# A change to a kernel

A Trainium2 kernel in Tile. Each change is traced through the code before it is run; then its result is given, and at the end why.

## The inputs

From the reference program:

~~~python
D_MODEL = 1024
BATCH = 1
SEQ = 1024
DEPTH = 2
DEC_BATCH = 8
DEC_SEQ = 8
PAST_LEN = 1024
PAGE_SIZE = 128
N_MIXERS = 2
N_ATTN_LAYERS = (DEPTH + 1) // 2
N_RNN_LAYERS = DEPTH // 2
WINDOWS = (128, 512, 2048)
DILATIONS = (1, 4, 16)
N_GROUPS = 3
HEADS_PER_GROUP = 8
HEAD_DIM = 128
N_HEADS = N_GROUPS * HEADS_PER_GROUP
QKV_WIDTH = N_HEADS * HEAD_DIM
ATTN_WIDTH = HEADS_PER_GROUP * HEAD_DIM
Q_BLK = 128
N_BUCKETS = 32
MAX_DISTANCE = 2048
D_RNN = 1280
RNN_BLOCKS = 10
RNN_BLOCK_W = D_RNN // RNN_BLOCKS
CONV_W = 4
LRU_C = 8.0
EPS = 1e-6
NEG = -1e30
kernel_name = 'hybrid_dilated_attn_rglru_step'
_drawn_inputs = setup_inputs
def setup_inputs(seed: int = 0) -> dict:
    key = jax.random.key(seed)
    ks = iter(jax.random.split(key, 40))
    def nrm(shape, scale):
        return jax.random.normal(next(ks), shape, jnp.float32) * scale
    NA, NR = N_ATTN_LAYERS, N_RNN_LAYERS
    in_w = 3 * QKV_WIDTH + ATTN_WIDTH
    u = jax.random.uniform(next(ks), (NR, D_RNN), jnp.float32, 0.9, 0.999)
    a_base = u ** (1.0 / LRU_C)
    lam = jnp.log(a_base) - jnp.log1p(-a_base)
    kv_shape = lambda w: (NA, DEC_BATCH, min(w, PAST_LEN), 2, HEADS_PER_GROUP, HEAD_DIM)
    return {
        'x_prompt': nrm((BATCH, SEQ, D_MODEL), 1.0),
        'x_sample': nrm((DEC_BATCH, DEC_SEQ, D_MODEL), 1.0),
        'cache_kv_w128': nrm(kv_shape(WINDOWS[0]), 1.0),
        'cache_kv_w512': nrm(kv_shape(WINDOWS[1]), 1.0),
        'cache_kv_w2048': nrm(kv_shape(WINDOWS[2]), 1.0),
        'state_rglru_h': nrm((NR, DEC_BATCH, D_RNN), 0.5),
        'state_rglru_conv': nrm((NR, DEC_BATCH, CONV_W - 1, D_RNN), 1.0),
        'attn_norm': 1.0 + nrm((NA, D_MODEL), 0.05),
        'attn_w_in': nrm((NA, D_MODEL, in_w), D_MODEL ** -0.5),
        'attn_q_norm': 1.0 + nrm((NA, HEAD_DIM), 0.05),
        'attn_k_norm': 1.0 + nrm((NA, HEAD_DIM), 0.05),
        'attn_w_out': nrm((NA, ATTN_WIDTH, D_MODEL), ATTN_WIDTH ** -0.5),
        'rel_bias': nrm((N_BUCKETS, N_HEADS), 0.5),
        'rnn_norm': 1.0 + nrm((NR, D_MODEL), 0.05),
        'rnn_w_in': nrm((NR, D_MODEL, 2 * D_RNN), D_MODEL ** -0.5),
        'rnn_conv_w': nrm((NR, CONV_W, D_RNN), CONV_W ** -0.5),
        'rnn_conv_b': nrm((NR, D_RNN), 0.02),
        'rnn_gate_a_w': nrm((NR, RNN_BLOCKS, RNN_BLOCK_W, RNN_BLOCK_W), RNN_BLOCK_W ** -0.5),
        'rnn_gate_a_b': nrm((NR, RNN_BLOCKS, RNN_BLOCK_W), 0.1),
        'rnn_gate_x_w': nrm((NR, RNN_BLOCKS, RNN_BLOCK_W, RNN_BLOCK_W), RNN_BLOCK_W ** -0.5),
        'rnn_gate_x_b': nrm((NR, RNN_BLOCKS, RNN_BLOCK_W), 0.1),
        'rnn_lambda': lam,
        'rnn_w_out': nrm((NR, D_RNN, D_MODEL), D_RNN ** -0.5),
    }
def setup_inputs(seed=0):
    import zlib
    import numpy as np
    out = dict(_drawn_inputs(seed))
    spreads = {}
    factors = {'attn_q_norm': 8.0}
    for name, (base, spread) in spreads.items():
        noise = np.random.default_rng([zlib.crc32(name.encode()), seed]).standard_normal(out[name].shape)
        drawn = base * np.exp(spread * noise) if base else spread * noise
        out[name] = __import__('jax').numpy.asarray(drawn.astype(out[name].dtype))
    for name, factor in factors.items():
        out[name] = (out[name] * factor).astype(out[name].dtype)
    return out
~~~

## The kernel

This version passes the check below. Parts that the changes do not touch are left out, as marked.

~~~python
import contextlib
import math
import numpy as np
import concourse.bass as bass
import concourse.tile as tile
from concourse import mybir
from concourse.masks import make_identity
F32 = mybir.dt.float32
F32R = mybir.dt.float32r
BF16 = mybir.dt.bfloat16
AF = mybir.ActivationFunctionType
OP = mybir.AluOpType
AX = mybir.AxisListType
S, D = 1024, 1024
NB, NT = 8, 8
NS = NB * NT
H, DH = 8, 128
QKV = 3072
DR = 1280
NBK = DR // 128
# ... lines 21 to 28 left out
OW = 130
def t5_bucket(n):
    half = NBUCKETS // 2
    n = np.asarray(n)
    nf = np.maximum(n, 1).astype(np.float32)
    large = half + (np.log(nf / np.float32(half)) / np.float32(math.log(MAXDIST / half))
                    * np.float32(NBUCKETS - half)).astype(np.int32)
    return np.where(n < half, n, np.minimum(large, NBUCKETS - 1))
# ... lines 37 to 43 stand in the diff
ND, WB = 4, 6
HB = 288
QP, QD, VP, VD = 2, 1, 2, 1
KWA, KWB = 'DQDQD', 'PPPPP'
D0P = 1
# ... lines 49 to 56 left out
RATE = 0, 4.5, 4.5, 4
JW = 4
GC = (2, 2), (1.2, 1.2)
WRATE = 3
PVA, PVB = 'PAPAP', 'PDPAP'
ACT_HEADS = (8,9,10,11,12,17,18,19,21,22,23)
class Trunk:
# ... lines 64 to 69 stand in the diff
    def scr(self, name, shape):
        return self.ext[name] if name in self.ext else self.p_dram.tile(shape, F32, name=name)
    def evac(self, out, in_, w=(1, 1)):
        a, b = w
        self._ev += 1
        if self._ev % (a + b) < a:
            self.nc.scalar.copy(out, in_)
        else:
            self.nc.vector.tensor_copy(out, in_)
    def split(self, hi, lo, x):
        self.last_split = self.nc.scalar.copy(hi, x).ins
        self.nc.vector.tensor_tensor(out=lo, in0=x, in1=hi.bitcast(F32), op=OP.subtract)
    def load_w(self, aps, width):
        nc = self.nc
        out = []
        for i in range(0, len(aps), 2):
# ... lines 86 to 91 left out
            hi, lo, r = w[:, 0, :, :width], w[:, 1, :, :width], raw[:, :, :width]
            if self.pool_split:
                if self.pool_split > 1:
                    nc.gpsimd.tensor_copy(hi, r)
                else:
                    nc.scalar.copy(hi, r)
                nc.gpsimd.tensor_tensor(out=lo, in0=r, in1=hi.bitcast(F32), op=OP.subtract)
            else:
                self.split(hi, lo, r)
            out += [(w, 0), (w, 1)]
        return out
    def w_cols(self, src, nk, c0, width):
        return self.load_w([src[k * 128:(k + 1) * 128, c0:c0 + width] for k in range(nk)], width)
    def gemm(self, ps, st_hi, st_lo, ws, width, also=None):
# ... lines 106 to 120 stand in the diff
        if ps is None:
            ps = self.ps_g.tile([128, 512], F32, name="ps_gs", tag="g")[:, :width]
            for k in range(n):
                self.gemm_s1(ps, st, ws, k, width)
        up = pool.tile([64, self.wmax], F32, name="sup", tag=tags[0], bufs=1)
        nc.scalar.copy(up[:, :width], ps[64:128])
        raw = pool.tile([64, self.wmax], F32, name="sraw", tag=tags[1], bufs=1)
        nc.scalar.copy(raw[:, :width], ps[0:64])
        nc.vector.tensor_tensor(out=raw[:, :width], in0=raw[:, :width], in1=up[:, :width], op=OP.add)
        return raw
    def rstd(self, ssq, n, width, pool, np_=128):
        nc = self.nc
        ms = pool.tile([128, 8], F32, name="ms", tag="ms", bufs=2)
        nc.vector.tensor_scalar(ms[:np_, :n], ssq, 1.0 / width, EPS, op0=OP.mult, op1=OP.add)
        rs = pool.tile([128, 8], F32, name="rs", tag="rs", bufs=3)
        nc.gpsimd.tensor_tensor(out=rs[:np_, :n], in0=ms[:np_, :n], in1=self.mhalf[:np_, :n], op=OP.pow)
        return rs
    def normed(self, x, np_, gbc, out, pool):
        nc = self.nc
        ss = pool.tile([128, 1], F32, name="ss1", tag="ss1", bufs=3)
        nc.scalar.activation(out, x, AF.Square, accum_out=ss[:np_])
        rs = self.rstd(ss[:np_], 1, D, pool, np_)
        nc.vector.scalar_tensor_tensor(out, x, rs[:np_, 0:1], gbc[:np_], op0=OP.mult, op1=OP.mult)
    def transposed_split(self, xn, hi, lo, np_=128):
        nc = self.nc
        for kh in range(2):
            pt = self.ps_t.tile([128, 4, 128], F32, name="pt", tag="t")
            for k in range(4):
                c = (4 * kh + k) * 128
                nc.tensor.transpose(pt[:, k, :np_], xn[:np_, c:c + 128], self.ident[:np_, :np_])
            self.split(hi(4 * kh), lo(4 * kh), pt[:, :, :np_])
    def consts(self):
        nc, I = self.nc, self.I
        p = self.p_c
        self.ident = p.tile([128, 128], F32, name="ident")
        make_identity(nc, self.ident)
        self.mhalf = p.tile([128, 8], F32, name="mhalf")
        nc.vector.memset(self.mhalf, -0.5)
        self.kg = p.tile([128, DH], F32, name="kg")
        nc.scalar.dma_start(self.kg, dap(I["attn_k_norm"], 0, [[0, 128], [1, DH]]))
        self.qgs = p.tile([64, DH], F32, name="qgs")
        qgw = I["attn_q_norm"]
        nc.scalar.dma_start(self.qgs, dap(qgw, 0, [[0, 64], [1, DH]]))
        nc.vector.tensor_scalar(self.qgs, self.qgs, DH ** -0.5, None, op0=OP.mult)
        self.qgc = p.tile([128, 1], F32, name="qgc")
        nc.scalar.dma_start(self.qgc, dap(qgw, 0, [[1, 128], [1, 1]]))
        nc.vector.tensor_scalar(self.qgc, self.qgc, DH ** -0.5, None, op0=OP.mult)
    def rel_rows(self, gg):
        nc, I = self.nc, self.I
        for q in ((2, 3) if gg == 2 else (gg,)):
            g = min(q, 2)
            rel = self.p_d.tile([H, NBUCKETS], F32, name="rel", tag="pr", bufs=2)
            nc.scalar.dma_start(rel, dap(I["rel_bias"], g * H, [[1, H], [3 * H, NBUCKETS]]))
            R = self.p_d.tile([H, RL], F32, name="R", tag="kv", bufs=KVB)
            nc.vector.memset(R, NEG)
            st = 2 if q == 3 else 1
            last = 128 // st
            bk = t5_bucket(np.arange(last + 1) * DILS[g])
            j0 = 0
            while j0 <= last:
                j1 = j0
                while j1 < last and bk[j1 + 1] == bk[j0]:
                    j1 += 1
                b, n = int(bk[j0]), j1 - j0 + 1
                nc.gpsimd.tensor_copy(R[:, 255 - st * j1:256 - st * j0:st],
                                      rel[:, b:b + 1] if n == 1 else rel[:, b:b + 1].to_broadcast([H, n]))
                j0 = j1 + 1
            d = self.p_dram.tile([H, RL], F32, name=f"Rd{q}")
            nc.scalar.dma_start(d, R)
            self.R[q] = d
        self.RT[gg] = self.p_dram.tile([H, 128, RL], F32, name=f"Re{gg}")
    def rel_copies(self, g):
        q = 3 if g == 2 else g
        self.nc.scalar.dma_start(self.RT[g], dap(self.R[q], 0, [[RL, H], [0, 128], [1, RL]]))
    def x_view(self, at):
        return self.X[:, 2 * at:2 * at + 16].rearrange("p (k q) s -> p q k s", q=2)
    def reorder(self, g):
        for n, u in enumerate(range(16) if g == 2 else reversed(range(16))):
            eng = REORDER[n % len(REORDER)]
            for b in range(2):
                if g == 2:
                    o = self.X[:, u, 512 * b:512 * b + 512].rearrange("p (r a s) -> p r a s", a=2, s=64)
                    i = self.X[:, u + 2].rearrange("p (a r s e) -> p e r a s", a=2, r=4, e=2)[:, b]
                else:
                    o = self.X[:, u + 2, 512 * b:512 * b + 512].rearrange("p (s i) -> p s i", i=8)
                    i = self.X[:, u].rearrange("p (i s) -> p s i", i=8)[:, 64 * b:64 * b + 64]
                if eng == "A":
                    self.nc.scalar.copy(o, i)
                else:
                    (self.nc.vector if eng == "D" else self.nc.gpsimd).tensor_copy(o, i)
        self.xt = self.x_view(0 if g == 2 else 1)
    def prep_x(self):
        nc, I, tc = self.nc, self.I, self.tc
        self.X = self.p_x.tile([128, 18, S], F32R, name="xt")
        self.xt = self.x_view(1)
        self.xs = self.p_x.tile([128, 8, 128], F32R, name="xs", tag="xs", bufs=1)
        with tc.tile_pool(name="xp", bufs=1, reuse_waits="tile", side="right") as p:
            gbc = p.tile([128, D], F32, name="gbc")
            nc.scalar.dma_start(gbc, dap(I["attn_norm"], 0, [[0, 128], [1, D]]))
            self.consts()
            self.dec_consts()
            for J in range(9):
                if J == JW:
                    self.pool_split = 1
                    self.ws0 = self.head_w(self.order[0], 0)
                np_ = 128 if J < 8 else 64
                x = p.tile([128, D], F32, name="xr", bufs=XB)
                if J < 8:
                    nc.sync.dma_start(x, dap(I["x_prompt"], (512 * (J // 4) + J % 4) * D, [[4 * D, 128], [1, D]]))
                    hi, lo = (self.xt[:, q, :, J * 128:J * 128 + 128] for q in range(2))
                else:
                    nc.sync.dma_start(x[:64], I["x_sample"].rearrange("b t d -> (b t) d"))
                    hi, lo = self.xs[:, :, :64], self.xs[:, :, 64:]
                xn = p.tile([128, D], F32, name="xn", bufs=3)
                self.normed(x[:np_], np_, gbc, xn[:np_], p)
                for f in range(2):
                    pool, tag = ((self.ps_s, "s"), (self.ps_t, "t"), (self.ps_o, "o"), (self.ps_d, "d"))[2 * (J % 2) + f]
# ... lines 238 to 244 stand in the diff
    def xcols(self, i):
        x, sl = self.xt, slice(128 * i, 128 * i + 128)
        return (lambda k: x[:, 0, k, sl]), (lambda k: x[:, 1, k, sl])
    def pair_rows(self, g, j, t, off, rs, width, first=0):
        a, b, c = [(256 * j, 1, 128), (512 * (j // 2) + 2 * (j % 2), 4, 1), (2 * j, 8, 1)][g]
        return dap(t, off + (a - first) * rs, [[b * rs, 128], [c * rs, 2], [1, width]])
    def head_bias(self, g, h):
        b = self.p_a.tile([128, 256], F32, name="bias", tag="bias", bufs=2)
# ... lines 253 to 329 stand in the diff
            if j == 1:
                self.out_in(0)
            if j % 2:
# ... lines 333 to 340 stand in the diff
        n, width = src.shape
        th = self.p_a.tile([128, 512], F32, name="th", tag="xn", bufs=2)[:n, :width]
# ... lines 343 to 407 stand in the diff
                for t in range(2):
                    nc.scalar.activation(xn[:, 0, t], xn[:, 0, t], AF.Copy, scale=rv[:, t, 0:1])
            else:
                nc.vector.tensor_tensor(out=xn[:, 0], in0=xn[:, 0], in1=rv[:, :, 0:1].to_broadcast([128, 2, 128]), op=OP.mult)
            for t in range(2):
                nc.vector.scalar_tensor_tensor(xn[:, 1, t], xn[:, 1, t], rs[:, 2 * t + 1:2 * t + 2], self.kg,
                                               op0=OP.mult, op1=OP.mult)
            if out_rows:
                for y, src in ((0, xn[:, 1]), (1, V[:, 2 * j:2 * j + 2, :128])):
                    if g == 0:
# ... lines 418 to 433 stand in the diff
        p = self.p_a
        raw = self.gemm_s(lambda k: self.xs[:, k, :], ws, 384, p)
        rv = raw.rearrange("p (y d) -> p y d", y=3)
        sq = p.tile([64, 2, 128], F32, name="ssq", tag="sup", bufs=1)
        nc.scalar.activation(sq, rv[:, 0:2], AF.Square)
        ss = p.tile([64, 2], F32, name="sss", tag="sss", bufs=2)
        nc.vector.tensor_reduce(out=ss, in_=sq, axis=AX.X, op=OP.add)
        rs = self.rstd(ss, 2, DH, p, 64)
        for y, gg in ((0, self.qgs), (1, self.kg[:64])):
            nc.vector.scalar_tensor_tensor(rv[:, y], rv[:, y], rs[:64, y:y + 1], gg, op0=OP.mult, op1=OP.mult)
        if g:
            nc.sync.dma_start(dap(self.sd[g], h * 128, [[3072, 64], [1024, 3], [1, 128]]), rv)
        else:
            nc.sync.dma_start(dap(self.q0, h * 1024, [[8192, 8], [128, 8], [1, 128]]), rv[:, 0])
            nc.sync.dma_start(dap(self.sd[g], 1024 + h * 128, [[3072, 64], [1024, 2], [1, 128]]), rv[:, 1:])
        L = CLEN[g]
        for y in range(2):
            nc.sync.dma_start(dap(O[3 + 2 * g], (L - 8) * 2048 + y * 1024 + h * 128,
                                  [[L * 2048, 8], [2048, 8], [1, 128]]), rv[:, 1 + y])
    def gate_cols(self, c0, width):
        nc = self.nc
        p = self.p_a
        ws = self.w_cols(self.I["attn_w_in"][0], 8, 3 * QKV + c0, width)
        for j in range(5):
            if j < 4:
                ps = [self.ps_g.tile([128, 512], F32, name="ps_g", tag="g") for _ in range(2)]
# ... lines 460 to 465 stand in the diff
            for src, dst in parts:
                self.gate_out(src, dst)
    def sample_attention(self):
        for n, *a in DEC:
            self.at = n
            yield 0.0
            yield from self.decode(*a) if a[0] else self.decode0(*a[1:])
    def background(self, n, x):
        self.credit += x
        while self.bg and self.at <= n and self.credit > 0:
            y = next(self.bg, None)
            if y is None:
                self.bg = None
            else:
                self.credit -= y
        if not self.bg or self.at > n:
            self.credit = min(self.credit, 0.0)
    def head_w(self, g, h):
# ... lines 484 to 490 stand in the diff
            for h in range(H):
                n0 = 8 * q + h
                if 8 * q + h in GATES:
                    c0 = 384 * GATES.index(8 * q + h)
                    self.gate_cols(c0, min(384, D - c0))
                ws = self.head_w(g, h) if n0 else self.ws0
                self.on_act = n0 in ACT_HEADS
                if n0 == 0:
                    with self.tc.issue_after(self.last_x):
# ... lines 500 to 505 stand in the diff
                    with self.tc.issue_after(self.last_act):
                        self.rel_copies(self.order[q + 1])
                self.copy(COPY_A.get(n0, 0), self.last_act)
        self.last_heads()
    def dec_consts(self):
# ... lines 511 to 513 left out
        nc.vector.tensor_reduce(out=self.bm, in_=self.ident.rearrange("p (x b) -> p b x", b=8), axis=AX.X, op=OP.add)
        self.ind1 = p.tile([128, 2, 8, 2, 4], F32, name="ind1")
        nc.vector.memset(self.ind1, 0.0)
        v = self.ident.rearrange("p (i r b) -> p b r i", b=8, i=4)
        for tq in range(2):
            nc.vector.tensor_reduce(out=self.ind1[:, tq, :, tq, :], in_=v, axis=AX.X, op=OP.add)
        self.ind2 = p.tile([128, 1, 64], F32, name="ind2")
        nc.vector.tensor_tensor(out=self.ind2[:, 0], in0=self.ident[:, :64], in1=self.ident[:, 64:], op=OP.add)
    def slot(self, g, y, i, tile_, c0, width):
# ... lines 523 to 526 left out
        if g < 2:
            if i == L // 16:
                nc.gpsimd.memset(tile_[64:], 0.0)
                nc.sync.dma_start(tile_[:64], dap(sd, (1 + y) * 1024 + c0, [[3072, 8], [8 * 3072, 8], [1, width]]))
                return
            nc.sync.dma_start(tile_, dap(cache, 16 * i * 2048 + off, [[2048, 16], [L * 2048, 8], [1, width]]))
            return
        if i == 32:
            nc.gpsimd.memset(tile_[64:], 0.0)
            nc.sync.dma_start(tile_[:64], dap(sd, (1 + y) * 1024 + c0, [[3072, 64], [1, width]]))
            return
        for q in range(2):
            r = 32 * i + 16 * q
            nc.sync.dma_start(tile_[64 * q:64 * q + 64], dap(cache, r * 2048 + off, [[L * 2048, 8], [2048, 8], [1, width]]))
    def copy_parts(self):
        for g, n in ((1, 2), (2, 4), (0, 1)):
            L = CLEN[g]
            w = (L - 8) * 2048 // n
            for b in range(0, NB, 2 if g == 0 else 1):
                for i in range(n):
# ... lines 547 to 549 left out
                    yield dap(self.O[3 + 2 * g], o, ap), dap(self.I[CACHES[g]], o + 8 * 2048, ap)
    def copy(self, n, after):
        with self.tc.issue_after(after):
            for _ in range(n):
                part = next(self.parts, None)
                if part:
                    self.nc.scalar.dma_start(*part)
    def dec_all(self, g, lm, C, op, out):
        nc = self.nc
        p = self.p_d
        pt = self.ps_d.tile([128, 512], F32, name="pd", tag="d")
        nc.tensor.transpose(pt[:C, :128], lm, self.ident)
# ... lines 562 to 570 left out
        pt = self.ps_d.tile([128, 512], F32, name="pd", tag="d")
        nc.tensor.transpose(pt[:, :C], ge[:C], self.ident[:C, :C])
        nc.vector.tensor_copy(out, pt[:, :C])
    def dec_softmax(self, *args):
        with self.tc.high_priority():
            self.dec_softmax_(*args)
    def dec_softmax_(self, g, s, TQ, h0, nh, ns):
# ... lines 578 to 588 left out
        nc.vector.tensor_reduce(out=l, in_=sv, axis=AX.X, op=OP.add)
        self.dec_all(g, l, C, OP.add, M[:, 0])
        d = self.ml[g]
        for q in range(2):
            off = q * 512 + h0
            if g == 0:
                nc.sync.dma_start(dap(d, off, [[64, 8], [8, 8], [1, nh]]), M[:8, q].rearrange("p (t h) -> p t h", t=8))
            elif g == 1:
                for tq in range(2):
                    nc.sync.dma_start(dap(d, off + 32 * tq, [[8, 4], [64, 8], [1, nh]]), M[:32, q, tq * nh:tq * nh + nh])
            else:
                nc.sync.dma_start(dap(d, off, [[8, 64], [1, nh]]), M[:64, q])
    def decode0(self, h0, nh):
# ... lines 602 to 608 left out
        for h in range(nh):
            nc.sync.dma_start(bd[:, h], dap(self.R[0], (h0 + h) * RL + 120, [[1, 16], [0, 8], [1, 136]]))
            nc.sync.dma_start(qr[:, h], dap(self.q0, (h0 + h) * 1024, [[8192, 8], [128, 8], [1, 128]]))
        qT = p.tile([128, nh, 64], F32, name="qT", tag="dq", bufs=1)
        pt = self.ps_d.tile([128, 4, 128], F32, name="pdk", tag="d")
        for h in range(nh):
            nc.tensor.transpose(pt[:, h, :64], qr[:, h], self.ident[:64, :64])
        nc.scalar.copy(qT, pt[:, :nh, :64])
        s = p.tile([128, 8, nh, 9], F32, name="ds0", tag="ds0", bufs=NS0)
        yield GQ
        for i0, n in tiles:
            kt = p.tile([128, ns, W], F32, name="kv0", tag="kv", bufs=KVB)
            for i in range(n):
                self.slot(0, 0, i0 + i, kt[:, i], h0 * 128, W)
            kv = kt.rearrange("p i (h d) -> p (i h) d", d=128)
            kT = p.tile([128, 8, 128], F32, name="kT", tag="pr", bufs=2)
            for a in range(0, n * nh, 4):
                b = min(4, n * nh - a)
                pt = self.ps_d.tile([128, 4, 128], F32, name="pdk", tag="d")
                for x in range(b):
                    nc.tensor.transpose(pt[:, x], kv[:, a + x], self.ident)
# ... lines 630 to 644 left out
        po = self.ps_d.tile([128, nh, 64], F32, name="pdo", tag="d")
# ... lines 646 to 661 left out
        pt = self.ps_d.tile([128, 4, 128], F32, name="pdk", tag="d")
# ... lines 663 to 668 left out
    def dtile(self, g, i, shape, tag, a, b):
        b = b if self.p_f is None else 0
        return (self.p_d.tile(shape, F32, name=tag + "1", tag=tag, bufs=a) if i % (a + b) < a else
                self.p_e.tile(shape, F32, name=tag + "2", tag=tag, bufs=b))
# ... lines 673 to 675 left out
    def decode(self, g, h0=0, nh=H):
# ... lines 677 to 680 left out
        N = H // nh
# ... lines 682 to 693 left out
            kt = p.tile(shape, F32, name="kv", tag="kv", bufs=KVB)
# ... lines 695 to 699 left out
                    (nc.vector if way == 'D' else nc.gpsimd).tensor_tensor(out=pr[c], in0=kt[c], in1=q[:, tq, c[2]].unsqueeze(1).to_broadcast(list(pr[c].shape)), op=OP.mult)
# ... lines 701 to 727 left out
            vt = p.tile(shape, F32, name="kv", tag="kv", bufs=KVB)
# ... lines 729 to 757 left out
        with self.tc.high_priority():
            for x0 in range(0, W, 512):
                po = self.ps_d.tile([128, 512], F32, name="pdo", tag="d")
# ... lines 761 to 771 left out
    def merged(self, p, o3, nm, l, np_, sign, out=None):
        nc = self.nc
        n = 4
        nM = p.tile([128, n], F32, name="nM", tag="nM", bufs=2)[:np_]
        nc.vector.tensor_reduce(out=nM, in_=nm.rearrange("p g h -> p h g"), axis=AX.X, op=OP.min if sign < 0 else OP.max)
        c = p.tile([128, 3, n], F32, name="cg", tag="cg", bufs=2)[:np_]
        nMb = nM.unsqueeze(1).to_broadcast([np_, 3, n])
        if sign < 0:
            nc.vector.tensor_tensor(out=c, in0=nMb, in1=nm, op=OP.subtract)
        else:
            nc.vector.tensor_tensor(out=c, in0=nm, in1=nMb, op=OP.subtract)
        nc.scalar.activation(c, c, AF.Exp)
        cl = p.tile([128, 3, n], F32, name="cl", tag="cl", bufs=2)[:np_]
        nc.vector.scalar_tensor_tensor(cl, c, 2.0, l, op0=OP.mult, op1=OP.mult)
        Z = p.tile([128, n], F32, name="Z", tag="Z", bufs=2)[:np_]
        nc.vector.tensor_reduce(out=Z, in_=cl.rearrange("p g h -> p h g"), axis=AX.X, op=OP.add)
        nc.vector.reciprocal(Z, Z)
        nc.vector.tensor_tensor(out=c, in0=c, in1=Z.unsqueeze(1).to_broadcast([np_, 3, n]), op=OP.mult)
        for h in range(n):
            a = o3(0, h)
            nc.vector.tensor_scalar(a, a, c[:, 0, h:h + 1], None, op0=OP.mult)
            for g in (1, 2):
                nc.vector.scalar_tensor_tensor(a if g == 1 or out is None else out[:, h], o3(g, h), c[:, g, h:h + 1], a, op0=OP.mult, op1=OP.add)
# ... lines 795 to 797 left out
        pt = self.ps_t.tile([128, 4, 128], F32, name="pt", tag="t")
# ... lines 799 to 814 left out
    def out_window(self, w, ys, gt, gts=None, yt=None):
# ... lines 816 to 818 left out
        for c0, width in ((0, 384), (384, 384), (768, 256)):
            ws = self.w_cols(I["attn_w_out"][0], 8, c0, width)
            gs = self.ps_o.tile([128, 512], F32, name="ps_gs", tag="o")[:, :width] if w else None
            for j in range(2):
                ps = [self.ps_g.tile([128, 512], F32, name="ps_g", tag="g") for _ in range(2)]
# ... lines 824 to 846 left out
    def sample_merge(self):
        nc = self.nc
        p = self.p_m
        gt, o, sg = self.gts, self.so, self.ssg
# ... lines 851 to 862 left out
    def rnn_in(self, y, m, dst):
        nc = self.nc
        p = self.p_m
        for i in range(y.shape[1]):
            xn = p.tile([128, D], F32, name="y1n", tag="y1n", bufs=2)
            self.normed(y[:m, i], m, self.gbc, xn[:m], p)
            for kh in range(2):
                pt = (self.ps_d, self.ps_t)[kh].tile([128, 4, 128], F32, name="pt", tag="dt"[kh])
# ... lines 871 to 925 left out
    def gemm_t(self, ws, yts):
        nc = self.nc
        ps = self.ps_g.tile([128, 3, 512], F32, name="ps_g3", tag="g")
        n = len(ws)
        for f in range(3):
            for k, (w, i) in enumerate(ws):
                o, hi, lo = (ps[:, 0], yts[0][:, 0, k, :], yts[0][:, 1, k, :]) if f == 0 else (
# ... lines 933 to 937 left out
    def rnn_x(self, c, yts):
        nc, I = self.nc, self.I
        p = self.p_r
        N = S + 88
# ... lines 942 to 965 left out
        th = p.tile([128, 2, N], F32, name="th", tag="th", bufs=1)
# ... lines 967 to 975 left out
        qq, bt = th[:, 0], th[:, 1]
        nc.scalar.activation(a, qq, AF.Exp, scale=self.c2[:, 0, c:c + 1], bias=self.c2[:, 0, c:c + 1])
        nc.scalar.activation(qq, qq, AF.Tanh, scale=self.c2[:, 1, c:c + 1], bias=self.c2[:, 1, c:c + 1])
# ... lines 979 to 981 left out
        nc.vector.scalar_tensor_tensor(bt, bt, 1.0, o, op0=OP.add, op1=OP.mult)
        nc.vector.scalar_tensor_tensor(bt, qq, 0.5, bt, op0=OP.mult, op1=OP.mult)
# ... lines 984 to 1009 left out
    def rnn_layer(self, yts):
# ... lines 1011 to 1014 left out
        self.hl = p.tile([128, NBK, 36], F32, name="hl")
# ... lines 1016 to 1024 left out
        H = []
# ... lines 1026 to 1032 left out
    def rnn_out(self, H):
        nc, I, O = self.nc, self.I, self.O
        p = self.p_r
        width = 256
        for q in range(4):
            c0 = q * width
            self.pool_split = 1 if q == 0 else 0
            ws = self.w_rows(I["rnn_w_out"][0], NBK, c0, width)
# ... lines 1041 to 1067 left out
    def rnn_states(self):
        nc, O = self.nc, self.O
        for m0 in range(0, NBK, 4):
# ... lines 1071 to 1074 left out
            st = self.p_r.tile([36, 512], F32, name="st", tag="a", bufs=1)
# ... lines 1076 to 1081 left out
    def program(self):
        tc, nc, I, O = self.tc, self.nc, self.I, self.O
        P = lambda name, **k: tc.alloc_tile_pool(name=name, reuse_waits="tile", **k)
# ... lines 1085 to 1087 left out
        self.ps_t, self.ps_d, self.ps_g, self.ps_s, self.ps_o = PS("pt", 1), PS("pd", 1), PS("pg", 4), PS("pss", 1), PS("po", 1)
# ... lines 1089 to 1092 left out
        self.p_x = P("x", bufs=1, side="right")
        self.p_d = P("d", bufs=1, side="right")
        self.late, self.R, self.RT, self.sgs = [], {}, {}, {}
        self.Od = [None] + [self.scr(f"Od{g}", [S, H * OW]) for g in (1, 2)]
        self.GTd = self.scr("GTd", [H, 2, DH, S])
        self.gd = self.scr("gd", [S, 1024])
# ... lines 1099 to 1107 left out
        self.p_a = P("a", bufs=2)
        self.p_e = P("e", bufs=1)
# ... lines 1110 to 1130 left out
        self.ps_g = PS("pg3", 2)
# ... lines 1132 to 1147 left out
def kernel(**inputs):
# ... lines 1149 to 1151 left out
    arrays, ins = {}, {}
    for name in _INS:
        a = np.ascontiguousarray(inputs[name])
        arrays[f"in_{name}_dram"] = a
        ins[name] = nc.dram_tensor(f"in_{name}_dram", a.shape, mybir.dt.from_np(a.dtype), kind="ExternalInput").ap()
# ... lines 1157 to 1161 left out
~~~

## The check

Each version is built for the chip and then run in the instruction-level simulator with its race detector on. The run must end, and the outputs must be finite and agree with the reference within bounds. A version can fail by a data race, a semaphore race, a deadlock, NaN or inf, wrong values, a read of memory that it has not written, or a refusal by the build. The simulator fills memory that was never written with NaN and refuses most reads of bytes that still belong to an earlier tile. Tile gives a tile its slot at its first write; tiles of one tag take their slots in the order in which the code first writes them, while other ready work may be reordered; a deadlock over slots is found when the kernel is built.

## Change 1, to the kernel above

~~~diff
--- before.py
+++ after.py
@@ -37,7 +37,7 @@
 def dap(t, off, dims):
     return bass.AP(tensor=t.tensor, offset=t.offset + off, ap=[list(d) for d in dims])
 CACHES = ("cache_kv_w128", "cache_kv_w512", "cache_kv_w2048")
-LAG, MD = 3, 0
+LAGS, LAGS_END = (3, 2, 3, 1, 1, 2), (2, 1, 2, 1, 0, 2)
 GATES = (16, 17)
 XB = 9
 REORDER = "DA"
@@ -64,6 +64,24 @@
     def __init__(self, tc, I, O):
         self.tc, self.nc, self.I, self.O = tc, tc.nc, I, O
         self._ev = 0
+    pe = None
+    def mm(self, op, *a, **k):
+        if self.pe is None:
+            return op(*a, **k)
+        with self.tc.issue_after(self.pe):
+            i = op(*a, **k)
+        self.pe = i.ins
+        return i
+    def later(self, stage, fn):
+        self.todo.append((self.now + self.lags[stage], (1, 0, 2, 3, 4, 5)[stage], len(self.todo), fn))
+    def beat(self):
+        self.now += 1
+        while True:
+            due = sorted(x for x in self.todo if x[0] <= self.now)
+            if not due:
+                break
+            self.todo.remove(due[0])
+            due[0][3]()
     ext = {}
     pool_split = 0
     order = (1, 2, 0)
@@ -106,15 +124,15 @@
         nc = self.nc
         n = len(ws)
         for k, (w, i) in enumerate(ws):
-            nc.tensor.matmul(ps, lhsT=st_hi(k), rhs=w[:, 0, i, :width], start=(k == 0), stop=False)
-            nc.tensor.matmul(ps, lhsT=st_hi(k), rhs=w[:, 1, i, :width], start=False, stop=False)
-            nc.tensor.matmul(ps, lhsT=st_lo(k), rhs=w[:, 0, i, :width], start=False, stop=(k == n - 1))
+            self.mm(nc.tensor.matmul, ps, lhsT=st_hi(k), rhs=w[:, 0, i, :width], start=(k == 0), stop=False)
+            self.mm(nc.tensor.matmul, ps, lhsT=st_hi(k), rhs=w[:, 1, i, :width], start=False, stop=False)
+            self.mm(nc.tensor.matmul, ps, lhsT=st_lo(k), rhs=w[:, 0, i, :width], start=False, stop=(k == n - 1))
             if also:
                 also(k)
     def gemm_s1(self, ps, st, ws, k, width):
         w, i = ws[k]
-        self.nc.tensor.matmul(ps, lhsT=st(k), rhs=w[:, 0, i, :width], start=(k == 0), stop=False)
-        self.nc.tensor.matmul(ps, lhsT=st(k), rhs=w[:, 1, i, :width], start=False, stop=(k == len(ws) - 1))
+        self.mm(self.nc.tensor.matmul, ps, lhsT=st(k), rhs=w[:, 0, i, :width], start=(k == 0), stop=False)
+        self.mm(self.nc.tensor.matmul, ps, lhsT=st(k), rhs=w[:, 1, i, :width], start=False, stop=(k == len(ws) - 1))
     def gemm_s(self, st, ws, width, pool, ps=None, tags=("sup", "sraw")):
         nc = self.nc
         n = len(ws)
@@ -238,7 +256,9 @@
                     pt = pool.tile([128, 4, 128], F32, name="ptx", tag=tag)[:, :, :np_]
                     for k in range(4):
                         c = 512 * f + 128 * k
-                        nc.tensor.transpose(pt[:, k], xn[:np_, c:c + 128], self.ident[:np_, :np_])
+                        i = nc.tensor.transpose(pt[:, k], xn[:np_, c:c + 128], self.ident[:np_, :np_]).ins
+                        if J == 0:
+                            self.last_t = i
                     self.split(hi[:, 4 * f:4 * f + 4], lo[:, 4 * f:4 * f + 4], pt)
                     if J == 7:
                         self.last_x = self.last_split
@@ -253,77 +273,130 @@
         c0 = 0 if g < 2 else 128
         self.nc.sync.dma_start(b[:, c0:], dap(self.RT[g], h * 128 * RL + 127 + c0, [[RL - 1, 128], [1, 256 - c0]]))
         return b
-    def att_pair(self, g, h, j, QT, KT, V, bt, ob):
-        nc = self.nc
-        kbs = []
+    def att_qk(self, P):
+        nc, p = self.nc, self.p_a
+        hd, j, xn = P["head"], P["j"], P["xn"]
+        if j == 0:
+            hd["QT"] = p.tile([128, 8, 128], F32, name="QT", tag="QT", bufs=2)
+            hd["KT"] = p.tile([128, 8, 128], F32, name="KT", tag="KT", bufs=2)
+        pt = self.ps_t.tile([128, 2, 2, 128], F32, name="ptq", tag="t")
+        for y in range(2):
+            for t in range(2):
+                self.mm(nc.tensor.transpose, pt[:, y, t, :], xn[:, y, t, :], self.ident)
+        self.last_act = nc.scalar.activation(hd["QT"][:, 2 * j:2 * j + 2, :], pt[:, 0], AF.Copy, scale=self.qgc).ins
+        if self.on_act:
+            nc.scalar.copy(hd["KT"][:, 2 * j:2 * j + 2, :], pt[:, 1])
+        else:
+            nc.vector.tensor_copy(hd["KT"][:, 2 * j:2 * j + 2, :], pt[:, 1])
+        self.later(1, lambda: self.att_scores(P))
+    def att_scores(self, P):
+        nc, g, h, j, hd = self.nc, P["g"], P["h"], P["j"], P["head"]
+        if g:
+            ob = self.p_e.tile([128, 2, OW], F32, name="o_sb", tag="o_sb", bufs=4)
+        else:
+            if self.p_f is None:
+                self.p_e.release()
+                self.p_f = self.pool("f", bufs=1)
+            f = j // 2
+            if j % 2 == 0:
+                self.own = self.p_f.tile([128, 4, OW], F32, name="own", tag="own", bufs=2)
+                o = self.p_f.tile([128, 2, 4, OW], F32, name="o12", tag="o12", bufs=2)
+                for k in (1, 2):
+                    nc.sync.dma_start(o[:, k - 1], dap(self.Od[k], 512 * f * H * OW + h * OW, [[H * OW, 128], [128 * H * OW, 4], [1, OW]]))
+                sg = None
+                if h < 6:
+                    sg = self.p_f.tile([128, 4, DH], F32, name="sg", tag="sg", bufs=2)
+                    nc.sync.dma_start(sg, dap(self.gd, 512 * f * D + h * DH, [[D, 128], [128 * D, 4], [1, DH]]))
+                hd[f] = (self.own, o, sg)
+            ob = hd[f][0][:, 2 * (j % 2):2 * (j % 2) + 2]
+        P["ob"] = ob
+        P["kbs"] = kbs = []
         for t in range(2):
             i = 2 * j + t
             prev = [[i - 1], [i - 4], []][g]
             kbs.append([q for q in prev if q >= 0] + [i])
         ps = self.ps_s.tile([128, 2, 256], F32, name="ps_s", tag="s")
-        pt = self.ps_t.tile([128, 4, 128], F32, name="pt", tag="t")
-        po = self.ps_o.tile([128, 2, 132], F32, name="ps_o", tag="o")
-        sb = self.p_a.tile([128, 2, 256], F32, name="s_sb", tag="s_sb", bufs=2)
+        P["sb"] = sb = self.p_a.tile([128, 2, 256], F32, name="s_sb", tag="s_sb", bufs=2)
         for t, kb in enumerate(kbs):
             nk = 128 * len(kb)
+            KT = hd["KT"]
             kv = KT[:, kb[0], :] if len(kb) == 1 else KT[:, kb[0]:kb[1] + 1:kb[1] - kb[0], :]
-            nc.tensor.matmul(ps[:, t, :nk], lhsT=QT[:, 2 * j + t, :], rhs=kv, start=True, stop=True)
-            nc.vector.tensor_tensor_reduce(out=sb[:, t, :nk], in0=ps[:, t, :nk], in1=bt[:, 256 - nk:], scale=-1.0,
+            self.mm(nc.tensor.matmul, ps[:, t, :nk], lhsT=hd["QT"][:, 2 * j + t, :], rhs=kv, start=True, stop=True)
+            nc.vector.tensor_tensor_reduce(out=sb[:, t, :nk], in0=ps[:, t, :nk], in1=hd["bias"][:, 256 - nk:], scale=-1.0,
                                            scalar=3e38, op0=OP.add, op1=OP.min, accum_out=ob[:, t, 129:130])
             nc.scalar.activation(sb[:, t, :nk], sb[:, t, :nk], AF.Exp, bias=ob[:, t, 129:130], scale=-1.0)
+        self.later(2, lambda: self.att_probs(P))
+    def att_probs(self, P):
+        pt = self.ps_t.tile([128, 4, 128], F32, name="pt", tag="t")
         n = 0
-        for t, kb in enumerate(kbs):
+        for t, kb in enumerate(P["kbs"]):
             for q in range(len(kb)):
-                nc.tensor.transpose(pt[:, n, :], sb[:, t, 128 * q:128 * q + 128], self.ident)
+                self.mm(self.nc.tensor.transpose, pt[:, n, :], P["sb"][:, t, 128 * q:128 * q + 128], self.ident)
                 n += 1
-        pT = self.p_a.tile([128, 4, 128], F32, name="pT", tag="pT", bufs=2)
+        P["pT"] = pT = self.p_a.tile([128, 4, 128], F32, name="pT", tag="pT", bufs=2)
         self.evac(pT[:, :n], pt[:, :n])
+        self.later(3, lambda: self.att_values(P))
+    def att_values(self, P):
+        nc, g, h, j, ob = self.nc, P["g"], P["h"], P["j"], P["ob"]
+        po = self.ps_o.tile([128, 2, 132], F32, name="ps_o", tag="o")
         n = 0
-        for t, kb in enumerate(kbs):
+        for t, kb in enumerate(P["kbs"]):
             for q, b in enumerate(kb):
-                nc.tensor.matmul(po[:, t, :129], lhsT=pT[:, n, :], rhs=V[:, b, :129],
-                                 start=(q == 0), stop=(q == len(kb) - 1))
+                self.mm(nc.tensor.matmul, po[:, t, :129], lhsT=P["pT"][:, n, :], rhs=P["head"]["V"][:, b, :129],
+                        start=(q == 0), stop=(q == len(kb) - 1))
                 n += 1
         self.evac(ob[:, :, :129], po[:, :, :129])
-    def att_part(self, g, h, j, *args):
-        nc = self.nc
         if g:
-            ob = self.p_e.tile([128, 2, OW], F32, name="o_sb", tag="o_sb", bufs=4)
-            self.att_pair(g, h, j, *args, ob)
             nc.sync.dma_start(self.pair_rows(g, j, self.Od[g], h * OW, H * OW, OW), ob)
+        elif j % 2:
+            self.later(4, lambda: self.att_merge(h, j // 2, *P["head"][j // 2]))
+    def att_merge(self, h, f, own, o, sg):
+        nc = self.nc
+        st = self.p_f.tile([128, 2, 3, 4], F32, name="mst", tag="mst", bufs=2)
+        nc.scalar.copy(st[:, :, 0], own[:, :, 128:130].rearrange("p i y -> p y i"))
+        for k in range(2):
+            nc.scalar.copy(st[:, :, 1 + k], o[:, k, :, 128:130].rearrange("p i y -> p y i"))
+        out = None
+        if h >= 6:
+            if f not in self.mt:
+                p, tag, bufs = (self.p_x, "xs", 1) if f else (self.p_a, "QT", 2)
+                self.mt[f] = p.tile([128, 2, 4, DH], F32, name="mt", tag=tag, bufs=bufs)
+            out = self.mt[f][:, h - 6]
+        self.merged(self.p_f, lambda k, i: (o[:, k - 1, i, :DH] if k else own[:, i, :DH]), st[:, 1], st[:, 0], 128, -1, out)
+        if h >= 6:
+            self.done.add((h, f))
             return
-        f = j // 2
-        if j % 2 == 0:
-            o = self.p_f.tile([128, 3, 4, OW], F32, name="o3", tag="o3", bufs=2)
-            for k in (1, 2):
-                nc.sync.dma_start(o[:, k], dap(self.Od[k], 512 * f * H * OW + h * OW, [[H * OW, 128], [128 * H * OW, 4], [1, OW]]))
-            self.late.append((h, f, o))
-            if h < 6:
-                sg = self.p_f.tile([128, 4, DH], F32, name="sg", tag="sg", bufs=2)
-                nc.sync.dma_start(sg, dap(self.gd, 512 * f * D + h * DH, [[D, 128], [128 * D, 4], [1, DH]]))
-                self.sgs[h, f] = sg
-        o = self.late[-1][2]
-        self.att_pair(g, h, j, *args, o[:, 0, 2 * (j % 2):2 * (j % 2) + 2])
+        nc.vector.tensor_tensor(out=sg, in0=own[:, :, :DH], in1=sg, op=OP.mult)
+        def turn():
+            pt = self.ps_o.tile([128, 4, 128], F32, name="pto", tag="o")
+            for k in range(4):
+                self.mm(nc.tensor.transpose, pt[:, k], sg[:, k], self.ident)
+            hl = [o[:, q].rearrange("p k d -> p (k d)")[:, :512].bitcast(F32R) for q in range(2)]
+            self.split(hl[0], hl[1], pt.rearrange("p k t -> p (k t)"))
+            nc.sync.dma_start(self.GTd[h, :, :, 512 * f:512 * f + 512].rearrange("q d t -> d q t"),
+                              o.rearrange("p q k d -> p q (k d)")[:, :, :512])
+        self.later(5, turn)
     def last_heads(self):
         nc = self.nc
         p = self.p_a
         c0 = D - 2 * DH
         ws = self.w_cols(self.I["attn_w_in"][0], 8, 3 * QKV + c0, 2 * DH)
         self.gate_out(self.gemm_s(lambda k: self.xs[:, k, :], ws, 256, p)[:, :256], self.gs[:, c0:])
+        self.beat()
         for j in range(4):
             ps = self.ps_g.tile([128, 2, 256], F32, name="ps_g", tag="g")
             for t in range(2):
                 hi, lo = self.xcols(2 * j + t)
                 self.gemm(ps[:, t], hi, lo, ws, 256)
+                self.beat()
             g = p.tile([128, 2, 2, DH], F32, name="gf", tag="xn", bufs=2)
             gv, src = g.rearrange("p t h d -> p t (h d)"), ps
             nc.scalar.activation(gv, src, AF.Tanh, scale=0.5)
             nc.vector.scalar_tensor_tensor(gv, gv, 1.0, src, op0=OP.add, op1=OP.mult)
             self.background(24, RATE[3])
-            while len(self.line) > max(0, 1 - j):
-                self.next_att()
             f = j // 2
-            self.merge_late([x for x in self.late if x[1] == f and len(self.line) < 2])
+            while not {(6, f), (7, f)} <= self.done:
+                self.beat()
             for h in range(2):
                 m = self.mt[f][:, h, j % 2 * 2:j % 2 * 2 + 2]
                 nc.vector.tensor_tensor(out=m, in0=m, in1=g[:, :, h], op=OP.mult)
@@ -333,8 +406,10 @@
                 for h in range(2):
                     pt = self.ps_t.tile([128, 4, 128], F32, name="pt", tag="t")
                     for k in range(4):
-                        nc.tensor.transpose(pt[:, k], self.mt[f][:, h, k], self.ident)
+                        self.mm(nc.tensor.transpose, pt[:, k], self.mt[f][:, h, k], self.ident)
                     self.split(*(self.xt[:, q, 6 + h, 512 * f:512 * f + 512] for q in range(2)), pt.rearrange("p k t -> p (k t)"))
+        assert not self.todo
+        self.pe = None
         self.out_in(1)
     def gate_out(self, src, dst):
         nc = self.nc
@@ -343,65 +418,32 @@
         nc.scalar.activation(th, src, AF.Tanh, scale=0.5)
         nc.vector.scalar_tensor_tensor(th, th, 1.0, src, op0=OP.add, op1=OP.mult)
         nc.sync.dma_start(dst, th)
-    def att_merge(self, h, f, o):
-        nc = self.nc
-        sg = self.sgs.pop((h, f))
-        self.merged(self.p_f, lambda k, i: o[:, k, i, :DH], o[:, :, :, 129], o[:, :, :, 128], 128, -1)
-        nc.vector.tensor_tensor(out=sg, in0=o[:, 0, :, :DH], in1=sg, op=OP.mult)
-        pt = self.ps_t.tile([128, 4, 128], F32, name="pt", tag="t")
-        for k in range(4):
-            nc.tensor.transpose(pt[:, k], sg[:, k], self.ident)
-        hl = [o[:, 1 + q].rearrange("p k d -> p (k d)")[:, :512].bitcast(F32R) for q in range(2)]
-        self.split(hl[0], hl[1], pt.rearrange("p k t -> p (k t)"))
-        nc.sync.dma_start(self.GTd[h, :, :, 512 * f:512 * f + 512].rearrange("q d t -> d q t"),
-                          o[:, 1:].rearrange("p q k d -> p q (k d)")[:, :, :512])
-    def next_att(self):
-        a = self.line.pop(0)
-        if a[0] == 0 and self.p_f is None:
-            self.p_e.release()
-            self.p_f = self.pool("f", bufs=1)
-        self.att_part(*a)
-        done = [x for x in self.late if x[:2] != (a[1], a[2] // 2)] if a[2] % 2 == MD else []
-        self.merge_late(done)
-    def merge_late(self, done):
-        self.late = [x for x in self.late if x not in done]
-        for x in done:
-            (self.att_merge if x[0] < 6 else self.last_merge)(*x)
-    def last_merge(self, h, f, o):
-        if f not in self.mt:
-            p, tag, bufs = (self.p_x, "xs", 1) if f else (self.p_a, "QT", 2)
-            self.mt[f] = p.tile([128, 2, 4, DH], F32, name="mt", tag=tag, bufs=bufs)
-        self.merged(self.p_f, lambda k, i: o[:, k, i, :DH], o[:, :, :, 129], o[:, :, :, 128], 128, -1, self.mt[f][:, h - 6])
     def qkv_head(self, g, h, ws):
         nc, O = self.nc, self.O
         p = self.p_a
         kvp, keep = O[2 + 2 * g], min(WINDOWS[g], S)
-        QT = p.tile([128, 8, 128], F32, name="QT", tag="QT", bufs=2)
-        KT = p.tile([128, 8, 128], F32, name="KT", tag="KT", bufs=2)
-        V = p.tile([128, 8, OW], F32, name="V", tag="V", bufs=2)
-        nc.gpsimd.memset(V[:, :, 128:129], 1.0)
-        bt = self.head_bias(g, h)
+        hd = {"bias": self.head_bias(g, h)}
+        n = 8 * self.order.index(g) + h
         for j in range(4):
-            ps = [self.ps_g.tile([128, 512], F32, name="ps_g", tag="g") for _ in range(2)]
+            xn = p.tile([128, 2, 2, 128], F32, name="xn", tag="xn", bufs=3)
+            ss = p.tile([128, 2, 2], F32, name="ss", tag="ss", bufs=2)
             for t in range(2):
                 hi, lo = self.xcols(2 * j + t)
-                self.gemm(ps[t][:, :384], hi, lo, ws, 384)
-            if j == 3 and h == H - 1 and g != self.order[-1]:
-                self.reorder(self.order[self.order.index(g) + 1])
-            if len(self.line) >= LAG:
-                self.next_att()
-            n = 8 * self.order.index(g) + h
-            self.background(n, RATE[n // 8])
-            pv = [x[:, :384].rearrange("p (y d) -> p y d", y=3) for x in ps]
-            out_rows = (g == 0 and j == 3) or (g == 1 and j >= 2) or g == 2
-            xn = p.tile([128, 2, 2, 128], F32, name="xn", tag="xn", bufs=2)
-            ss = p.tile([128, 2, 2], F32, name="ss", tag="ss", bufs=2)
-            for t in range(2):
-                nc.scalar.copy(xn[:, :, t], pv[t][:, :2])
-                nc.scalar.copy(V[:, 2 * j + t, :128], pv[t][:, 2])
+                ps = self.ps_g.tile([128, 512], F32, name="ps_g", tag="g")
+                self.gemm(ps[:, :384], hi, lo, ws, 384)
+                self.beat()
+                if j == 3 and t and h == H - 1 and g != self.order[-1]:
+                    self.reorder(self.order[self.order.index(g) + 1])
+                if j + t == 0:
+                    hd["V"] = V = p.tile([128, 8, OW], F32, name="V", tag="V", bufs=2)
+                    nc.gpsimd.memset(V[:, :, 128:129], 1.0)
+                pv = ps[:, :384].rearrange("p (y d) -> p y d", y=3)
+                nc.scalar.copy(xn[:, :, t], pv[:, :2])
+                nc.scalar.copy(V[:, 2 * j + t, :128], pv[:, 2])
                 for y in range(2):
                     junk = p.tile([128, 128], BF16, name="sqj", tag="sqj", bufs=1)
                     nc.scalar.activation(junk, xn[:, y, t], AF.Square, accum_out=ss[:, t, y:y + 1])
+            out_rows = (g == 0 and j == 3) or (g == 1 and j >= 2) or g == 2
             rs = self.rstd(ss.rearrange("p t y -> p (t y)"), 4, DH, p)
             rv = rs[:, :4].rearrange("p (t y) -> p t y", y=2)
             if self.on_act:
@@ -418,16 +460,9 @@
                         nc.sync.dma_start(dap(kvp, y * 1024 + h * 128, [[2048, 128], [1, 128]]), src[:, 1])
                     else:
                         nc.sync.dma_start(self.pair_rows(g, j, kvp, y * 1024 + h * 128, 2048, 128, S - keep), src)
-            pt = self.ps_t.tile([128, 2, 2, 128], F32, name="ptq", tag="t")
-            for y in range(2):
-                for t in range(2):
-                    nc.tensor.transpose(pt[:, y, t, :], xn[:, y, t, :], self.ident)
-            self.last_act = nc.scalar.activation(QT[:, 2 * j:2 * j + 2, :], pt[:, 0], AF.Copy, scale=self.qgc).ins
-            if self.on_act:
-                nc.scalar.copy(KT[:, 2 * j:2 * j + 2, :], pt[:, 1])
-            else:
-                nc.vector.tensor_copy(KT[:, 2 * j:2 * j + 2, :], pt[:, 1])
-            self.line.append((g, h, j, QT, KT, V, bt))
+            P = {"g": g, "h": h, "j": j, "head": hd, "xn": xn}
+            self.later(0, lambda P=P: self.att_qk(P))
+            self.background(n, RATE[n // 8])
         self.sample_head(g, h, ws)
     def sample_head(self, g, h, ws):
         nc, O = self.nc, self.O
@@ -460,6 +495,7 @@
                 for t in range(2):
                     hi, lo = self.xcols(2 * j + t)
                     self.gemm(ps[t][:, :width], hi, lo, ws, width)
+                    self.beat()
                 parts = [(ps[t][:, :width], self.gd[256 * j + 128 * t:256 * j + 128 * t + 128, c0:c0 + width]) for t in range(2)]
             else:
                 parts = [(self.gemm_s(lambda k: self.xs[:, k, :], ws, width, p)[:, :width], self.gs[:, c0:c0 + width])]
@@ -484,7 +520,9 @@
         return self.load_w([dap(self.I["attn_w_in"][0], k * 128 * 10240 + g * 1024 + h * 128, [[10240, 128], [QKV, 3], [1, 128]])
                             for k in range(8)], 384)
     def attention_phase(self):
-        self.line, self.p_f, self.mt = [], None, {}
+        self.todo, self.now, self.lags, self.done = [], 0, LAGS, set()
+        self.pe = self.last_t
+        self.p_f, self.mt = None, {}
         self.bg, self.credit, self.at = self.sample_attention(), 0.0, 0
         next(self.bg)
         for q, g in enumerate(self.order):
@@ -500,6 +538,8 @@
                         self.rel_rows(self.order[0])
                         self.rel_copies(self.order[0])
                 self.pool_split = int(n0 + 1 in PSPLIT)
+                if n0 == 23:
+                    self.lags = LAGS_END
                 self.qkv_head(g, h, ws)
                 if h == 2 and q < 2:
                     self.rel_rows(self.order[q + 1])
~~~

### Trace

**Step 1. Hunks.**
- `LAG, MD` become `LAGS` and `LAGS_END`, delays per stage.
- `mm` chains PE instructions with `issue_after`. `later` and `beat` form a timed queue.
- `gemm`, `gemm_s1`: matmuls go through `mm`.
- `prep_x`: `last_t` is the last transpose of J = 0.
- `att_pair` splits into `att_scores`, `att_probs` and `att_values`; `att_qk` comes out of `qkv_head`, and `att_merge` and `turn` out of the old merge helpers. They touch, among others, tags QT, KT, s_sb, pT, own, o12, sg, mst and PSUM pools s, t, o.
- `last_heads`: beats, a `done` loop, an assert on `todo`.
- Old merge helpers go.
- `qkv_head`: one beat per row tile, `xn` bufs 3, V first written after a beat, `background` at the end.
- `gate_cols`: beats. `attention_phase`: new state, `LAGS_END` at `n0 == 23`.

**Step 2. Names and queue keys.** `self.pe = self.last_t` reads a name set in `prep_x`. `todo`, `now`, `lags`, `done`, `p_f` and `mt` are set before the first beat. Can `sorted` reach the lambdas? That needs two entries of one stage with one due time. Pairs are two beats apart, and the lag change is timed in step 6, where no such tie appears.

**Step 3. Steady timing.** Call T the `now` at which a pair is queued. With `LAGS`: qk T+3, scores T+5, probs T+8, values T+9, merge one beat after the odd pair's values, turn two beats later.
- `xn`: pair j+2 first writes its tile after beat T+3, where the qk of pair j is already traced. Three buffers suffice.
- The tag also carries `th` and `gf` with `bufs=2`. How the builder treats unequal counts is not printed. With two slots, `thB` of the gates would wait for transposes at T+3; those need only a later gate gemm with a free `ps_g` slot, so no cycle forms.
- `V`: the head after next first writes V after beat T3+9 (T3 being T of the last pair), the beat that traces the last values. `"bias"` is last read at T3+5 and its successor's load is traced no earlier than T3+8. Both close.
- `QT`, `KT`: one new tile per head and two slots; the earlier head's scores at T3+5 sort ahead of the new head's qk. Closed.
- `s_sb`, `bufs=2`: scores at S, S+2, S+4; the first tile is read by probs at S+3. Closed for steady lags.

**Step 4. Group 0 tiles.** For an even pair at T, `own`, `o12` and `sg` begin at T+5, merge is T+12, turn T+14, and the third tile of each tag begins at T+13. `own` is last read at T+12. The loads of the third `o` and `sg` must wait for the turn at T+14. Does the turn need them? The intervening scores write `own`, not `o`, and the loads are consumed only by the later merge. This delays without a cycle.

`self.p_e.release()`: the last group 2 pair queued at T has values at T+9. `gate_cols` supplies eight beats, head 16's first beat is T+9, and its first scores come at T+15. All `ob` writes are traced by then. Three `background` calls of head 16 precede the release, just as with the old lag of three.

**Step 5. Space.** `xn` adds 2048 bytes. `own` plus `o12` equals the old `o3` at 6240 bytes per set, and `mst` adds 192 for two. The pool total cannot be formed, since allocation lines are left out.

**Step 6. The change of lags.** Let T be the beat at which P22.3 is queued. No gate lies between heads 22 and 23, so `self.lags = LAGS_END` takes effect before beat T+1.
- P22.0: queued T-6, qk T-3, scores T-1; probs is set with old lag 3, due T+2.
- P22.1: queued T-4, qk T-1; scores set with old lag 2, due T+1; probs set with new lag 2, due T+3.
- P22.2: queued T-2, qk T+1; scores set with new lag 1, due T+2.
- P22.3: qk T+3, scores T+4.

Stage times stay distinct within each stage, which confirms step 2. At T+2, however, scores of P22.2 and probs of P22.0 are both due. The rank tuple `(1, 0, 2, 3, 4, 5)[stage]` gives scores 0 and probs 2, so scores P22.2 is traced first.

**Step 7. Does that order cost a slot?** `s_sb` has two slots, held by P22.0 (written T-1) and P22.1 (written T+1, read T+3). The third tile is first written by `tensor_tensor_reduce(out=sb[:, t, :nk], in0=ps[:, t, :nk]...` for t = 0 of P22.2. It must wait until P22.0's tile is released, hence for the transposes reading `P["sb"]` in `att_probs(P22.0)`.

Those transposes go through `self.mm`, so they are issued after `self.pe`. By then that is the score matmul t = 1 of P22.2.

Can matmul t = 1 go ahead without the reduction of t = 0? `ps` is `[128, 2, 256]` F32, 2048 bytes, one PSUM bank. The Trainium skill's PSUM page says two engines on one bank and quadrant collide even at disjoint columns, so they must be kept apart by bank; Tile's bank tracker serializes that pair within a tensor. In the code, matmul t = 0 precedes the VectorE read t = 0, which precedes matmul t = 1. Matmul t = 1 therefore waits for the reduction.

The cycle is: reduction t = 0 → slot of P22.0's `sb` → transposes of P22.0 → PE chain → matmul t = 1 → reduction t = 0. Reordering cannot help, as each edge is data, slot, PSUM bank or the explicit chain.

**Step 8. Remaining places.** At T+4, scores P22.3 needs P22.1's `sb`, read by probs at T+3, so that is fine. `mt[0]` takes a QT slot at T+4 after scores P22.3, which ranks ahead of it. `mt[1]` in tag `xs` is traced at T+7 before the last `xs` readers, but the third `own` it delays starts at T+9, after `gemm_s` of `last_heads` in the chain. No second cycle appears. The `done` loop ends, since each beat raises `now`.

**Step 9. Weighing.** The one fault found is the slot cycle at beat T+2 of head 23, present on every schedule and met while the kernel is built. It rests on the bank rule making matmul t = 1 wait for the reduction of t = 0. Secondary doubts are the unequal `bufs` on `xn` and the unseen space total. The forecast is a deadlock over the `s_sb` slots.

Verdict before the run: it deadlocks (chance of passing: 24 in 100).

### Result

The version was refused by the build.

~~~text
AssertionError: In a pool, same tags must have the same bufs, align_bytes and offset, but bufs 2 != 3 or align_bytes 32 != 32 or offset None != None for xn
  line 1150, in program: self.attention_phase()
  line 533, in attention_phase: self.gate_cols(c0, min(384, D - c0))
  line 503, in gate_cols: self.gate_out(src, dst)
  line 417, in gate_out: th = self.p_a.tile([128, 512], F32, name="th", tag="xn", bufs=2)[:n, :width]
~~~

## Trying a fix

The message says that one tag of one pool must have one `bufs`: for tag `xn` it met 2 against 3. The change set the first count with `name="xn", tag="xn", bufs=3` in `qkv_head`. The kernel's sixteen heads before the first gate register tag `xn` of `p_a` with three. At `n0` 16, which is in `GATES`, `gate_cols` calls `gate_out`, whose `th` still asks for two, and the assertion fires. Step 3 saw the unequal counts but left them open. `gf` in `last_heads` carries the same tag and the same old 2, so it would be refused later. A repair that keeps the shared tag must make the three requests equal. Raising `th` and `gf` to 3 keeps the third buffer that the change asked for; lowering `xn` would undo it.

~~~diff
--- before.py
+++ after.py
@@ -390,5 +390,5 @@
                 self.gemm(ps[:, t], hi, lo, ws, 256)
                 self.beat()
-            g = p.tile([128, 2, 2, DH], F32, name="gf", tag="xn", bufs=2)
+            g = p.tile([128, 2, 2, DH], F32, name="gf", tag="xn", bufs=3)
             gv, src = g.rearrange("p t h d -> p t (h d)"), ps
             nc.scalar.activation(gv, src, AF.Tanh, scale=0.5)
@@ -415,5 +415,5 @@
         nc = self.nc
         n, width = src.shape
-        th = self.p_a.tile([128, 512], F32, name="th", tag="xn", bufs=2)[:n, :width]
+        th = self.p_a.tile([128, 512], F32, name="th", tag="xn", bufs=3)[:n, :width]
         nc.scalar.activation(th, src, AF.Tanh, scale=0.5)
         nc.vector.scalar_tensor_tensor(th, th, 1.0, src, op0=OP.add, op1=OP.mult)
~~~

All three printed requests for tag `xn` of `p_a` now say 3, so the assertion closes. The tag already held three slots when it fired, and `th` and `gf` are no larger than `xn`, so no space is added. The refusal came before head 23 was traced. It therefore says nothing against the slot cycle of step 7 over `s_sb`, which recounting supports and which this patch leaves. A deadlock is the likelier outcome. Chance of passing: 22 in 100.

The patched version deadlocked.

~~~text
DeadlockException: Deadlock detected!
Tile kv0_15522 (needed by I-15523, InstDMACopy from kernel.py::572) is waiting for a slot of tag 'kv' of pool 'd' (bufs=4); all of that tag's slots are held by kv0_15214, kv0_15247, kv0_15347, kv0_15504.
Tile o12_14563 (needed by I-14564, InstDMACopy from kernel.py::305) is waiting for a slot of tag 'o12' (without tag= or offset=, a tile's tag is its name) of pool 'f' (bufs=2); all of that tag's slots are held by o12_13960, o12_14304.
Tile wraw_15646 (needed by I-15647, InstDMACopy from kernel.py::108) is waiting for a slot of tag 'raw' of pool 'raw' (bufs=2); all of that tag's slots are held by wraw_15038, wraw_15044.
[cut]
~~~

### A second try, on top of the first

The first cause was right: the `xn` assertion is gone, and a deadlock that it hid shows. The message is cut and does not print `s_sb`, but `o12_14563` likely belongs to pair 22.2. One slot holder, `o12_13960`, would be head 21's second half, whose `turn` (due T+4) is chained through `mm` behind pair 22.2's score matmuls. The `kv0` and `raw` waits are likely consequences. The root is step 7's cycle: at T+2 stage 1 ranks before stage 2, so the third `s_sb` write waits for transposes chained after matmul t = 1, which waits for that write's reduction. The change's rank tuple and `LAGS_END` set it off. A repair must trace `att_probs` first. Ranking probs 0, scores 1, qk 2 does so without space, and scores still precede qk.

~~~diff
--- before.py
+++ after.py
@@ -74,5 +74,5 @@
         return i
     def later(self, stage, fn):
-        self.todo.append((self.now + self.lags[stage], (1, 0, 2, 3, 4, 5)[stage], len(self.todo), fn))
+        self.todo.append((self.now + self.lags[stage], (2, 1, 0, 3, 4, 5)[stage], len(self.todo), fn))
     def beat(self):
         self.now += 1
~~~

At T+2 the transposes of pair 22.0 now enter the PE chain before the scores of 22.2, so its `sb` slot can be freed. With `LAGS`, probs fall on other beats than qk and scores, so earlier order is unchanged. With `LAGS_END`, each probs reads scores traced at least two beats earlier. The third `own` waits only for a merge off the PE chain, and `mt[0]` still follows the last read of its QT slot. The cut message and left-out lines may hide another cycle. Chance of passing: 77 in 100.

The patched version passed the check.

The pass confirms that equal counts for `xn` and probs ranked first clear both refusals; the patched version was not run on a chip. It does not confirm which tiles the deadlock message named, and the rank was not run without the equal counts. The second try gave T+4 for the `turn` of head 21's second half. It is due at T+3: the values of pair 21.3 fall on T+1, when `LAGS_END` already holds, so their merge falls on T+1 and the `turn` two beats later. That is still behind the scores of pair 22.2 in the chain. The patch cures the fault for the check. It gives up tracing scores before probs on a shared beat. A third `s_sb` buffer, untried, would break the same cycle if the pool has room for it, so tracing probs first is not the only possible repair, as the second try's "must" suggests.

## Why change 1 failed

The rule that decides the first refusal comes from the message: all tiles of one tag in one pool share one buffer count. Before the change, the `xn` and `th` tiles of `p_a` both asked for two, and so did `gf`. The `xn` in `prep_x` also asks for three, but it lives in the separate pool `xp`.

The second fault has its own rule. A chain made by `issue_after` turns trace order into issue order on the PE. When no other slot of the tag can come free, chained work that frees a slot must therefore stand in the chain ahead of any instruction that cannot run until the slot has been taken. Before the change there was no such chain, and `att_pair` traced a pair's scores and transposes together, before the next pair's scores.

On a chip. The build refuses this version, so no program exists and nothing reaches a chip.

The trace in hindsight. Step 3 went wrong. It saw that "The tag also carries `th` and `gf` with `bufs=2`", then said the treatment of unequal counts was not printed and reasoned on as if two slots might apply. Step 9 left it as a secondary doubt. The other printed tags shared by `mt` agree: `QT` and `mt` both have 2, `xs` has 1 at both sites.

The ranking was wrong as well. The cycle of step 7 belongs to head 23, while `gate_out` runs before head 16, and a count is compared at the `tile` call, before any deadlock is looked for.

The runs bear step 7 out. With the counts equal, the build met a deadlock, and putting probs ahead of scores on a shared beat was enough to clear it. In the patched version the transposes of P22.0 and the scores of P22.2 still fall on T+2, but in the order that frees the slot first.

To carry over. When a change alters `bufs` on one tile, find every other `tile` call with that tag in the same pool, helpers included, and compare the counts before tracing any slots. Where a chain fixes the order of an engine, check at each shared beat that the reader which frees a slot is traced before the work that waits for it.
